# A change to a kernel

A Trainium2 kernel in raw Bass. Each change is traced through the code before it is run; then its result is given, and at the end why.

## The inputs

From the reference program:

~~~python
D_MODEL = 1024
BATCH = 1
SEQ = 256
DEPTH = 2
DEC_BATCH = 8
DEC_SEQ = 4
PAST_LEN = 1024
PAGE_SIZE = 128
C_CONV = 512
CONV_W = 31
N_HEADS = 8
N_KV = 2
HG = N_HEADS // N_KV
HEAD_DIM = 64
CMP_LEN = 32
CMP_STRIDE = 16
CMP_HID = 64
SLC_BLK = 64
N_SEL = 16
WINDOW = 512
ROPE_THETA = 10000.0
WIN_QBLK = 128
SLC_QBLK = 64
D_FF = ((-(-8 * D_MODEL // 3) + 255) // 256) * 256
ALPHA = (2.0 * DEPTH) ** 0.25
BETA = (8.0 * DEPTH) ** -0.25
LN_EPS = 1e-5
MASK_VALUE = -1e30
FORCE_SCORE = 1e4
KV_W = N_KV * HEAD_DIM
SPLIT_SIZES = (C_CONV, C_CONV, N_HEADS * HEAD_DIM, KV_W, KV_W, KV_W, KV_W, KV_W, KV_W, 3 * N_HEADS, D_MODEL, D_MODEL)
D_IN = sum(SPLIT_SIZES)
SCALE = HEAD_DIM ** -0.5
kernel_name = 'hybrid_conformer_nsa_decode_step'
~~~

The reference program's inputs, by name, type and shape:

~~~text
x_prompt: float32 [1, 256, 1024]
x_sample: float32 [8, 4, 1024]
cache_cmp_k: float32 [2, 80, 128, 2, 64]
cache_cmp_v: float32 [2, 80, 128, 2, 64]
cache_slc_k: float32 [2, 80, 128, 2, 64]
cache_slc_v: float32 [2, 80, 128, 2, 64]
state_win_k: float32 [2, 8, 512, 2, 64]
state_win_v: float32 [2, 8, 512, 2, 64]
state_conv: float32 [2, 8, 30, 512]
page_table: int32 [8, 8]
w_in: float32 [2, 1024, 4376]
cmp_pe_k: float32 [2, 32, 64]
cmp_w1_k: float32 [2, 32, 64, 64]
cmp_w2_k: float32 [2, 64, 64]
cmp_pe_v: float32 [2, 32, 64]
cmp_w1_v: float32 [2, 32, 64, 64]
cmp_w2_v: float32 [2, 64, 64]
conv_w: float32 [2, 31, 512]
conv_b: float32 [2, 512]
conv_ln_g: float32 [2, 512]
conv_ln_b: float32 [2, 512]
w_conv_out: float32 [2, 512, 1024]
w_attn_out: float32 [2, 512, 1024]
w_o: float32 [2, 1024, 1024]
ln1_g: float32 [2, 1024]
ln1_b: float32 [2, 1024]
w_gate: float32 [2, 1024, 2816]
w_up: float32 [2, 1024, 2816]
w_down: float32 [2, 2816, 1024]
ln2_g: float32 [2, 1024]
ln2_b: float32 [2, 1024]
~~~

## The kernel

This version passes the check below. Parts that the changes do not touch are left out, as marked.

~~~python
from contextlib import ExitStack
import numpy as np
import concourse.bass as bass
from concourse import mybir
F32 = mybir.dt.float32
F32R = mybir.dt.float32r
I32 = mybir.dt.int32
ALU = mybir.AluOpType
ACT = mybir.ActivationFunctionType
AX = mybir.AxisListType.X
P = 128
DEPTH, D_MODEL, SEQ, DEC_B, DEC_T = 2, 1024, 256, 8, 4
TOK = SEQ + DEC_B * DEC_T
TOKX = TOK + 2
# ... lines 15 to 21 left out
ALPHA = (2.0 * DEPTH) ** 0.25
# ... lines 23 to 26 left out
KD = D_MODEL // P
# ... lines 28 to 31 left out
PAGES = PAST // PAGE
# ... lines 33 to 41 left out
O_WO = O_MIX + 2 * KD
O_GU = O_WO + KD
O_DOWN = O_GU + 2 * KF
OUTS = O_DOWN + KD
SLOTS = 3
PAIRS = 3
AHEAD = SLOTS + PAIRS
EARLY = 18
FIRST_GU = CH_IN + CH_MIX + CH_WO
LEAD = EARLY + PAIRS
# ... lines 52 to 54 left out
for _n, _w in [("conv_w", KC * CONV_W), ("conv_b", KC), ("cg", KC), ("cb", KC), ("g1", KD), ("b1", KD), ("g2", KD),
               ("b2", KD), ("nsa", KD * 24), ("pek", 16), ("pev", 16)]:
    SMALL[_n] = slice(_at, _at + _w)
# ... lines 58 to 61 left out
for _n, _w in [("ident", P), ("turn", P), ("mean_c", P), ("group", P), ("cos", TOK), ("sin", TOK),
               ("causal", 2 * P), ("cmp_mask", HALF * 16), ("seen", HALF), ("new_mask", 2 * NEW), ("win_mask", 4),
               ("head", 8), ("spread", 2 * P), ("own_kv", 2), ("block", 14), ("masked", 14)]:
    CONST[_n] = slice(_at, _at + _w)
# ... lines 66 to 110 left out
def decoder_kernel(nc, xT, consts, page_table, weights, small, w1, w2, cmp_pages, slc_pages, win, past_u,
                   yT, kv_out, p_conv_out, s_conv_out, win_out):
    with ExitStack() as ctx:
        def tile(name, *free):
            return ctx.enter_context(nc.sbuf_tensor(name, [P] + list(free), F32))
        class Signal:
            def __init__(self, name, per_layer, unit=1, ahead=True):
                self.ahead = ahead
                self.sem, self.per_layer, self.unit, self.name = ctx.enter_context(nc.semaphore(name)), per_layer, unit, name
                self.count = 0
            def __call__(self, layer, k):
                assert (-self.per_layer if self.ahead else 0) < k <= self.per_layer, (self.name, k)
                return self.sem, layer * (self.per_layer * self.unit) + (self.per_layer * self.ahead + k) * self.unit
            def up(self, instruction):
                self.count += 1
                instruction.then_inc(self.sem, self.unit)
                return self.count
            def begin(self, eng):
                eng.sem_inc(self.sem, self.per_layer * self.unit)
            def end(self):
                assert self.count == self.per_layer, (self.name, self.count, self.per_layer)
        x_hi = ctx.enter_context(nc.sbuf_tensor("x_hi", [P, KD, TOKX], F32R))
        x_lo = ctx.enter_context(nc.sbuf_tensor("x_lo", [P, KD, TOKX], F32R))
# ... lines 134 to 143 left out
        resv = res[:, :].rearrange("p (k t) -> p k t", k=KD)
# ... lines 145 to 152 left out
        nsa_hi = ctx.enter_context(nc.sbuf_tensor("nsa_hi", [P, KD, 24], F32R))
        nsa_lo = ctx.enter_context(nc.sbuf_tensor("nsa_lo", [P, KD, 24], F32R))
# ... lines 155 to 200 left out
        w_hi = ctx.enter_context(nc.sbuf_tensor("w_hi", [P, PAIRS, 8, P], F32R))
        w_lo = ctx.enter_context(nc.sbuf_tensor("w_lo", [P, PAIRS, 8, P], F32R))
# ... lines 203 to 206 left out
        table = ctx.enter_context(nc.sbuf_tensor("table", [1, DEC_B * PAGES], I32))
        bank = [ctx.enter_context(nc.psum_tensor("proj%d" % i, [P, 512], F32)) for i in range(2)]
        ps_s = ctx.enter_context(nc.psum_tensor("ps_s", [P, 2, 512], F32))
        ps_w = ctx.enter_context(nc.psum_tensor("ps_w", [P, 512], F32))
        ps_t = ctx.enter_context(nc.psum_tensor("ps_t", [P, 2, 512], F32))
        ps_o = ctx.enter_context(nc.psum_tensor("ps_o", [P, 512], F32))
# ... lines 213 to 236 left out
        small_in = Signal("small_in", 3, 16)
# ... lines 238 to 287 left out
        x_ready = Signal("x_ready", 2 * KD)
# ... lines 289 to 303 left out
        x_lo_ready = Signal("x_lo_ready", 3 * KD)
# ... lines 305 to 308 left out
        conv_lo_ready = Signal("conv_lo_ready", 1)
        attn_lo_ready = Signal("attn_lo_ready", 2)
        pool_order = Signal("pool_order", POOL_ORDER)
        lo_ready = Signal("lo_ready", CHUNKS)
        conv_s_ready = Signal("conv_s_ready", 1)
        conv_act = Signal("conv_act", 1)
        spread_read = Signal("spread_read", 1)
        gneg1 = Signal("gneg1", 2)
        gimp = Signal("gimp", 2)
        gneg2 = Signal("gneg2", 2)
        gp_ready = Signal("gp_ready", 2)
        gpt_dve = Signal("gpt_dve", 2)
        gcopy_ready = Signal("gcopy_ready", 2)
        go_ready = Signal("go_ready", 2)
        us_read = Signal("us_read", 8)
        uneg = Signal("uneg", 8)
        up_ready = Signal("up_ready", 8)
        uo_ready = Signal("uo_ready", 8)
        mixed_ready = Signal("mixed_ready", KD)
# ... lines 328 to 334 stand in the diff
        carrier_pe = ctx.enter_context(nc.semaphore("carrier_pe"))
        carrier_act = ctx.enter_context(nc.semaphore("carrier_act"))
        carrier_sp = ctx.enter_context(nc.semaphore("carrier_sp"))
        y_stored = ctx.enter_context(nc.semaphore("y_stored"))
        def last_out(j):
            if j < CH_IN:
                return j
            j -= CH_IN
            if j < CH_MIX:
                return O_MIX + 2 * j + 1
            j -= CH_MIX
            if j < CH_WO:
                return O_WO + j
            j -= CH_WO
            if j < CH_GU:
                return O_GU + j
            j -= CH_GU
# ... lines 352 to 359 left out
                return out_done, last_out(j) + 1
            return down_used, n + 1 - sum((8 * m + 8) % KF == 0 for m in range(n))
        def page_user(i):
            return (h_done, i + 2) if i < 4 else (gpv_done, (i - 4) // 2 + 1)
        def block_shifted(layer, which, c):
            if c <= SEED:
                return shifted(layer, 3 * which + min(c // 2, 2) + 1)
            o = (O_WO, O_DOWN)[which] + c
            return out_read[o % 2](layer, o // 2 + 1)
        def turn_of(i):
            return (i + 1) % 5
        def half_of(i):
            return 1 if i == 4 else i % 2
        def layers(eng):
            return eng.Fori(0, DEPTH)
        block = ctx.enter_context(nc.Block())
        @block.sync
# ... lines 377 to 385 stand in the diff
            def load_chunk(layer, j, source=None):
                slot = j % SLOTS
                user, back = before(j, CHUNKS, SLOTS)
                sp.wait_ge(*lo_ready(layer, user + 1 - back * CHUNKS))
                chunk_in[slot].up(sp.dma_start(wch[:, slot], weights[bass.ds(layer if source is None else source, 1), j].rearrange(
                    "a p (k n) -> p (a k) n", k=8)))
            def read_numbers(i, first=0, n=2 * PAGES):
                return [sp.value_load(table[0:1, bass.ds((i % 4) * 2 * PAGES + j, 1)], min_val=0, max_val=POOL - 1)
                        for j in range(first, first + n)]
            def load_pages(layer, i, first=0, n=2 * PAGES, numbers=None):
                slot = i % PG_SLOTS
                source = cmp_pages if i < 4 else slc_pages
                if numbers is None:
                    numbers = read_numbers(i, first, n)
                if first == 0:
                    user, back = before(i, 8, PG_SLOTS)
                    sig, count = page_user(user)
                    wait_alone(*sig(layer, count - back * sig.per_layer))
                for j, page in zip(range(first, first + n), numbers):
                    sp.dma_start(pg[:, slot, bass.ds(j, 1)], source[bass.ds(layer, 1), bass.ds(page, 1)].rearrange(
                        "a b p n -> p (a b) n")).then_inc(pages_in[slot].sem, 16)
            def load_window(layer, gr, rows=range(DEC_B // 2)):
                if rows[0] == 0:
                    wait_alone(*gpv_done(layer, gr))
                    wait_alone(*win_stored(layer, gr))
                for b in rows:
                    sp.dma_start(wn[:, b:b + 1], win[bass.ds(layer, 1), 4 * gr + b:4 * gr + b + 1].rearrange(
                        "a b p n -> p (a b) n")).then_inc(win_in.sem, 16)
            def load_past(layer):
                wait_alone(*conv_s_ready(layer, 0))
                wait_alone(*conv_stored(layer, 0))
                past_in.up(sp.dma_start(u_s[:], past_u[bass.ds(layer, 1)].rearrange("a p c b t -> p (a c) b t")))
# ... lines 418 to 428 stand in the diff
                    if EARLY - 2 * PAGES <= j < EARLY:
                        n = j - (EARLY - 2 * PAGES)
                        if first:
                            load_pages(layer, n // PAGES, 2 * n % (2 * PAGES), 2)
                        else:
                            load_pages(layer, 1, n, 1)
                if first:
                    load_window(layer, 0)
            def body(layer, more):
                numbers = {3: read_numbers(3)}
                for j in range(LEAD, CHUNKS):
                    load_chunk(layer, j)
                    if j == EARLY + AHEAD - 2:
                        numbers[4] = read_numbers(4)
                    if j == EARLY + AHEAD - 1:
                        load_pages(layer, 3, numbers=numbers[3])
                        load_pages(layer, 4, numbers=numbers[4])
# ... lines 446 to 450 left out
                    if 0 <= n < 4:
                        load_window(layer, 1, [n])
                    n = j - (EARLY + AHEAD + 5)
                    if 0 <= n < 4:
                        load_pages(layer, 7, 4 * n, 4)
                    n = j - (CHUNKS - CH_DOWN - CH_GU) - 1
                    if more and 0 <= n < 2 * PAGES:
                        load_pages(layer + 1, 0, n, 1)
                    if more and 0 <= n - 2 * PAGES < 8 and n % 2 == 0:
                        load_window(layer + 1, 0, [(n - 2 * PAGES) // 2])
                    if more and n == 2 * PAGES + 8:
                        load_past(layer + 1)
            lead(0, True)
            with sp.Fori(0, DEPTH - 1) as layer:
                body(layer, True)
                lead(layer + 1, False)
# ... lines 467 to 475 stand in the diff
        @block.gpsimd
        def _(pool):
            for sig in (pool_order, lo_ready, conv_s_ready, half_centered):
                sig.begin(pool)
            pool.dma_start(cst[:], consts).then_inc(const_in, 16)
            pool.memset(u_p[:, :, 0:TAIL], 0.0)
            pool.memset(qs_raw[:], 0.0)
            pool.memset(qs_rot[:], 0.0)
            pool.memset(v_misc[:], 0.0)
            pool.memset(k_cmp[:], 0.0)
            pool.memset(drop[:], 0.0)
            pool.memset(kp_cmp[:], 0.0)
            pool.memset(eps[:], EPS).then_inc(zeroed, 1)
            def low_part(layer, n):
                pool.wait_ge(*hi_ready(layer, n + 1))
                raw = wch[:, n % SLOTS].rearrange("p k n -> p (k n)")
                hi = w_hi[:, n % PAIRS].rearrange("p k n -> p (k n)")
                lo = w_lo[:, n % PAIRS].rearrange("p k n -> p (k n)")
                for part in range(4):
                    cols = slice(2 * part * P, 2 * (part + 1) * P)
                    last = nc.gpsimd.tensor_tensor(lo[:, cols], raw[:, cols], hi[:, cols].bitcast(F32), ALU.subtract)
                lo_ready.up(last)
            for n in range(PAIRS):
                low_part(0, n)
            lo_ready.count = 0
            with layers(pool) as layer:
                for n in range(PAIRS, EARLY + PAIRS):
                    low_part(layer, n)
                pool.wait_ge(*out_read[1](layer, KC))
                pool.wait_ge(*small_in(layer, 3))
# ... lines 506 to 516 left out
                def center_half():
                    pool.wait_ge(*mean_copied(layer, 2))
                    for c in range(SEED, KD, 2):
                        two = resv[:, c:c + 2]
                        half_centered.up(nc.gpsimd.tensor_tensor(two, two, mean_sb.unsqueeze(1).broadcast_to([P, 2, TOK]), ALU.subtract))
                for n in range(EARLY + PAIRS, CHUNKS):
                    low_part(layer, n)
                for n in range(PAIRS):
                    low_part(layer + 1, n)
                    if n == PAIRS - 2:
                        center_half()
                pool.sem_inc(pool_order.sem, POOL_ORDER - pool_order.count)
                pool_order.count = POOL_ORDER
            for sig in (pool_order, lo_ready, conv_s_ready, half_centered):
                sig.end()
        @block.tensor
        def _(pe):
            mm = nc.tensor.matmul
# ... lines 535 to 541 stand in the diff
                state["out"] += 1
                pe.wait_ge(*out_read[o % 2](layer, o // 2))
                return bank[o % 2][:, 0:TOKX if O_GU <= o < O_DOWN else TOK]
            def project_x(layer, o, j, first):
                x = (mix_hi, mix_lo) if O_WO <= o < O_GU else (x_hi, x_lo)
                n = TOKX if O_GU <= o < O_DOWN else TOK
                ps = start_out(layer, o)
                pe.wait_ge(*lo_ready(layer, j + 1))
                hi, lo = w_hi[:, j % PAIRS], w_lo[:, j % PAIRS]
                for kb in range(KD):
                    if first is not None:
                        pe.wait_ge(*x_lo_ready(layer, first + kb + 1))
                    if o in (EARLY - 2, EARLY - 1):
                        compress_rows(layer, o - (EARLY - 2), kb)
                    mm(ps, hi[:, kb], x[0][:, kb, 0:n], start=kb == 0, stop=False)
                    mm(ps, lo[:, kb], x[0][:, kb, 0:n], start=False, stop=False)
                    last = mm(ps, hi[:, kb], x[1][:, kb, 0:n], start=False, stop=kb == KD - 1)
                    if first == -KD and kb < KD - 1:
                        for _ in range(STEADY["block"]):
                            mm(ps_m[:, 0:TOK], hi[:, kb], x_hi[:, kb, 0:TOK], start=True, stop=True)
# ... lines 562 to 564 left out
            def down(layer, n):
                ps = start_out(layer, O_DOWN + n)
                for kb in range(KF):
# ... lines 568 to 573 left out
                    hi, lo = w_hi[:, j % PAIRS, blk % 8], w_lo[:, j % PAIRS, blk % 8]
# ... lines 575 to 580 left out
            def branch_out(layer, n):
# ... lines 582 to 585 left out
                for kb in range(4):
                    if n == KD and kb in (0, 3):
                        pe.wait_ge(*attn_lo_ready(layer, 1 + kb // 3))
                    hi, lo = w_hi[:, j % PAIRS, 4 * (n % 2) + kb], w_lo[:, j % PAIRS, 4 * (n % 2) + kb]
# ... lines 590 to 609 left out
            def features_end(layer, which, step):
# ... lines 611 to 615 left out
                if step == 1:
# ... lines 617 to 619 left out
                    stat_done.up(mm(mean_ps, k("mean_c"), resv[:, KD - 1], start=False, stop=True))
# ... lines 621 to 645 left out
            def second(layer, i):
# ... lines 647 to 650 left out
                pe.sem_inc(carrier_pe, 1)
# ... lines 652 to 665 left out
            def unit_scores(layer, u):
# ... lines 667 to 673 left out
                for g in range(2):
                    rows = slice(64 * g, 64 * g + 64)
                    toks = slice(t * P, t * P + P)
# ... lines 677 to 709 left out
            def group_scores(layer, gr):
# ... lines 711 to 722 left out
                for b in range(4):
# ... lines 724 to 726 left out
                    slot, first = pages_of(gr, b)
                    for h in range(2):
                        mm(ps_s[32 * b:32 * b + 32, h, :], qs_rot[:, 4 * gr + b], pg[:, slot, first + 4 * h:first + 4 * h + 4, 0:P],
# ... lines 730 to 747 left out
            def group_values(layer, gr):
# ... lines 749 to 752 left out
                for i in range(13):
                    for b in range(4):
                        slot, first = pages_of(gr, b)
                        if i < 8:
                            v = pg[:, slot, first + i, P:2 * P]
# ... lines 758 to 766 left out
            with layers(pe) as layer:
# ... lines 768 to 772 left out
                for kb in range(KD):
                    dst = ps_o[0:24, 0:TOK]
                    mm(dst, nsa_hi[:, kb], x_hi[:, kb, 0:TOK], start=kb == 0, stop=False)
                    mm(dst, nsa_lo[:, kb], x_hi[:, kb, 0:TOK], start=False, stop=False)
                    last = mm(dst, nsa_hi[:, kb], x_lo[:, kb, 0:TOK], start=False, stop=kb == KD - 1)
# ... lines 778 to 856 left out
                    if n == SEED:
                        features_seed(layer, 0)
                for n in range(2 * KF):
                    project_x(layer, O_GU + n, FIRST_GU + n, KD if n == 0 else None)
                for n in range(KD):
                    down(layer, n)
                    if n == SEED:
                        features_seed(layer, 1)
                for step in range(3):
                    features_end(layer, 1, step)
                keep_busy(STEADY["norm"])
            for sig in (out_done, down_used, gates_turned, gout_turned, gates_done, turned, v_turned, h_done, w2_done, stat_done, spread_done, gm_done, gs_done,
                        gsum_done, gt_done, gpv_done, us_done, ut_done, upv_done):
                sig.end()
        @block.scalar
        def _(act):
            owned = (act_order, conv_hi_ready, attn_hi_ready, hid_hi_ready, gates_act, hi_ready, x_hi_ready, gates_read, xc_ready, v_ready, h1_ready, hsq_ready, hth_ready, cmp_ready, squared, mean_squared, mean_copied, sd_ready,
# ... lines 874 to 882 stand in the diff
                act.wait_ge(*chunk_in[n % SLOTS](layer, n // SLOTS + 1))
                signal, count = last_use(user)
                act.wait_ge(*signal(layer, count - back * signal.per_layer))
                hi_ready.up(nc.scalar.activation(w_hi[:, n % PAIRS].rearrange("p k n -> p (k n)"),
                                                 wch[:, n % SLOTS].rearrange("p k n -> p (k n)"), ACT.Copy))
            def do(out, in_, func, sig=None, wait=True, **kw):
                i = nc.scalar.activation(out, in_, func, **kw)
                sig = sig or act_order
                n = sig.up(i)
                if wait:
                    act.wait_ge(*sig(now["layer"], n))
            def read_out(o, out, func, wait=False, **kw):
                act.wait_ge(*out_done(now["layer"], o + 1))
                i = nc.scalar.activation(out, bank[o % 2][:, 0:TOK], func, **kw)
                i.then_inc(out_read[o % 2].sem, 1)
            def h1_copy(layer, i):
                act.wait_ge(*h_done(layer, turn_of(i) + 1))
# ... lines 900 to 943 left out
            def conv_squares(layer):
                for part in range(2):
                    cols = slice(2 * part * TOK, 2 * (part + 1) * TOK)
# ... lines 947 to 951 left out
            def features_square(layer, which, n):
                act.wait_ge(*block_shifted(layer, which, 2 * n if n < 2 else n + 2))
                if n < 2:
                    do((sqv[:, 0:2], second_squares)[n], resv[:, 2 * n:2 * n + 2], ACT.Square, squared, wait=False)
                else:
                    do((third_squares[:, 0], third_squares[:, 1], sqv[:, KD - 2], sqv[:, KD - 1])[n - 2], resv[:, n + 2], ACT.Square,
                       squared, wait=False)
            def features_high(layer, c):
                do(x_hi[:, c, 0:TOK], resv[:, c], ACT.Copy, x_hi_ready, wait=False, scale=s("g1")[:, c:c + 1])
# ... lines 961 to 998 left out
                    do(v, v, ACT.Exp, wait=False, bias=top[:, 1:2], accum_out=total[:, 1:2])
                    v = res[:, C_WIN:C_CMP]
                    do(v, v, ACT.Exp, gexp2, bias=top[:, 2:3], accum_out=total[:, 2:3])
                else:
                    act.wait_ge(*gt_done(layer, gr + 1))
                    act.wait_ge(*upv_done(layer, 4 * gr))
                    if gr == 0:
                        act.wait_ge(*conv_lo_ready(layer, 1))
                    do(sq[:, 0:1024], ps_s[:].rearrange("p a n -> p (a n)"), ACT.Copy, gpt_act)
            def load_page(layer, i, j):
                slot = i % PG_SLOTS
                if j == 0:
                    user, back = before(i, 8, PG_SLOTS)
                    sig, count = page_user(user)
                    act.wait_ge(*sig(layer, count - back * sig.per_layer))
                    act.sem_inc(carrier_act, 1)
# ... lines 1015 to 1021 stand in the diff
            with layers(act) as layer:
                now["layer"] = layer
                between = iter(range(EARLY, O_MIX + KD))
                def fill_out():
                    o = next(between)
                    if o >= O_MIX:
                        if o % 2:
                            high_part(layer, CH_IN + (o - O_MIX) // 2 + PAIRS)
                        return
                    dst = gate_a[:, o - 18] if o < 26 else gate_b[:, o - 26]
                    read_out(o, dst, ACT.Tanh, scale=0.5)
                    high_part(layer, o + PAIRS)
                def chunk_read(o):
                    high_part(layer, o + PAIRS)
                    if EARLY - 2 * PAGES <= o:
                        load_page(layer, 2, o - (EARLY - 2 * PAGES))
# ... lines 1038 to 1076 left out
                act.dma_start(kv_out[bass.ds(layer, 1)].rearrange("a p c t -> p (a c) t"), kv[:]).then_inc(kv_stored.sem, 16)
# ... lines 1078 to 1083 left out
                act.dma_start(p_conv_out[bass.ds(layer, 1)].rearrange("a p c t -> p (a c) t"), u_p[:, :, SEQ:SEQ + TAIL]).then_inc(conv_stored.sem, 16)
                act.dma_start(s_conv_out[bass.ds(layer, 1)].rearrange("a p c b t -> p (a c) b t"), u_s[:]).then_inc(conv_stored.sem, 16)
# ... lines 1086 to 1093 left out
                def window_out(gr):
                    act.wait_ge(*win_in(layer, gr + 1))
                    act.dma_start(win_out[bass.ds(layer, 1), 4 * gr:4 * gr + 4].rearrange("a b p n -> p (a b) n"), wn[:]).then_inc(win_stored.sem, 16)
# ... lines 1097 to 1102 left out
                for at, (kind, n) in enumerate(JOBS):
# ... lines 1104 to 1123 left out
                    if (kind, n) in (("u", 5), ("u", 7)):
                        blocks = slice(0, 3) if n == 5 else slice(3, 4)
                        act.wait_ge(*uo_ready(layer, n + 1))
                        do(attn_hi[:, blocks], attn[:, blocks], ACT.Copy, attn_hi_ready, wait=False)
                for which in range(2):
                    if which == 0:
                        act.wait_ge(*x_sum(layer, 1))
                        do(res[:], res[:], ACT.Copy, ax_ready, scale=ALPHA)
                        for c in range(KD):
                            act.wait_ge(*mixed_ready(layer, c + 1))
                            do(mix_hi[:, c], gate_a[:, c], ACT.Copy, x_hi_ready, wait=False)
                            if c % 2:
                                high_part(layer, CH_IN + (KD + c) // 2 + PAIRS)
                        for n in range(KD - 1):
                            high_part(layer, CH_IN + CH_MIX + PAIRS + n)
# ... lines 1139 to 1151 left out
                        high_part(layer, CH_IN + CH_MIX + PAIRS + KD - 1)
                        do(warm[:], eps[:, 0:1], ACT.Tanh, wait=False)
                    else:
                        for i in range(KF):
# ... lines 1156 to 1160 left out
                            high_part(layer, FIRST_GU + 2 * i + PAIRS)
                            high_part(layer, FIRST_GU + 2 * i + PAIRS + 1)
                            if 2 <= i < 2 + KD:
                                c = i - 2
                                act.wait_ge(*normed(layer, 3 + c // 2))
                                do(resv[:, c], resv[:, c], ACT.Identity, x_ready, scale=alpha_gb[:, c:c + 1],
                                   bias=alpha_gb[:, KD + c:KD + c + 1], wait=False)
                            act.wait_ge(*hid_ready(layer, i + 1))
                            do(hid_hi[:, i], product_ps, ACT.Copy, hid_hi_ready, wait=False)
                        do(warm[:], eps[:, 0:1], ACT.Sqrt, wait=False)
                        n = SEED
                        for c in range(CH_DOWN - 1):
                            if n < KD - 1 and 8 * c + 7 >= KF * (n + 1) + 8:
                                if n == SEED:
                                    features_square(layer, 1, 0)
                                    features_square(layer, 1, 1)
                                features_square(layer, 1, n - 2)
                                n += 1
                            j = CHUNKS - CH_DOWN + PAIRS + c
                            high_part(*((layer, j) if j < CHUNKS else (layer + 1, j - CHUNKS)))
# ... lines 1181 to 1186 stand in the diff
                                act.wait_ge(*normed(layer, 7 + c // 2))
                            do(resv[:, c], resv[:, c], ACT.Identity, x_ready, scale=gn[:, c:c + 1], bias=bn[:, c:c + 1], wait=False)
                            if c:
                                act.wait_ge(*x_ready(layer, KD + c))
                                do(x_hi[:, c - 1, 0:TOK], resv[:, c - 1], ACT.Copy, x_hi_ready, wait=False)
# ... lines 1192 to 1198 stand in the diff
                sig.end()
        @block.vector
        def _(dve):
            v = nc.vector
# ... lines 1203 to 1212 stand in the diff
                sig = sig or dve_order
                n = sig.up(i)
                if wait:
                    dve.wait_ge(*sig(now["layer"], n))
            def read_out(o, i, wait=True):
                i.then_inc(out_read[o % 2].sem, 1)
                if wait:
                    dve.wait_ge(*out_read[o % 2](now["layer"], o // 2 + 1))
            def convolve(n):
                for _ in range(n):
                    c, tap = next(now["taps"])
                    so_far, in_ = tap_ps[:, c % 2], u_p[:, c, tap:tap + SEQ]
                    out = conv[:, c, 0:SEQ] if tap == CONV_W - 1 else so_far
                    if tap or c >= 2:
                        dve.wait_ge(*dve_order(now["layer"], now["tap_at"][c if tap else c - 2]))
                    if tap:
                        i = v.scalar_tensor_tensor(out=out, in0=in_, scalar=conv_w[:, c, tap:tap + 1], in1=so_far, op0=ALU.mult, op1=ALU.add)
# ... lines 1230 to 1277 left out
            def conv_center(layer):
                dve.wait_ge(*stat_done(layer, 1))
                for part in range(2):
                    two = conv[:, 2 * part:2 * part + 2]
                    do(v.tensor_tensor(two, two, conv_mean.unsqueeze(1).broadcast_to([P, 2, TOK]), ALU.subtract), centered, wait=False)
# ... lines 1283 to 1290 left out
            def features_in(layer, which, low):
                first = (O_WO, O_DOWN)[which]
                def shift(blocks, sig=None):
                    two = resv[:, blocks]
                    do(v.tensor_tensor(two, two, seed_ps.unsqueeze(1).broadcast_to([P, 2, TOK]), ALU.subtract), sig, wait=False)
                def squares_in(of, n, sig=None):
                    dve.wait_ge(*squared(layer, 2 + 6 * which + n))
                    do(v.tensor_tensor(sqv[:, 0:2], sqv[:, 0:2], of, ALU.add), sig)
                for n in range(KD):
                    o = first + n
                    dve.wait_ge(*out_done(layer, o + 1))
                    read_out(o, v.scalar_tensor_tensor(out=resv[:, n], in0=bank[o % 2][:, 0:TOK], scalar=0.5, in1=resv[:, n],
                                                       op0=ALU.mult, op1=ALU.add))
                    if n == 1:
                        do(v.tensor_tensor(sum_ps, resv[:, 0], resv[:, 1], ALU.add))
                    if n == 2:
                        do(v.tensor_tensor(sum_ps, sum_ps, resv[:, 2], ALU.add))
                    if n == 3:
                        do(v.tensor_tensor(sums, sum_ps, resv[:, 3], ALU.add), sum_ready)
                    if n == SEED:
                        dve.wait_ge(*stat_done(layer, 3 * which + 3))
                        shift(slice(0, 2), shifted)
                        shift(slice(2, 4), shifted)
                        shift(slice(4, 6), shifted)
                        shift(slice(6, 8))
                        dve.wait_ge(*dve_order(layer, dve_order.count))
                    if n == 5:
                        do(v.tensor_tensor(sum_ps, resv[:, 4], resv[:, 5], ALU.add))
# ... lines 1319 to 1321 left out
                    if n == 6:
                        do(v.tensor_tensor(sums, sum_ps, resv[:, 6], ALU.add), sum_ready)
# ... lines 1324 to 1328 left out
            def take_variance(layer, which, out):
                dve.wait_ge(*mean_copied(layer, which + 1))
                dve.wait_ge(*stat_done(layer, 3 * which + 5))
                do(v.scalar_tensor_tensor(out=out, in0=square_ps, scalar=0.5, in1=sqv[:, 0], op0=ALU.mult, op1=ALU.subtract), var_ready)
            def center(c):
                two = resv[:, c:c + 2]
                do(v.scalar_tensor_tensor(out=two, in0=mean_ps.unsqueeze(1).broadcast_to([P, 2, TOK]), scalar=-0.5, in1=two,
                                          op0=ALU.mult, op1=ALU.add))
            def features_norm(layer, low):
# ... lines 1338 to 1341 left out
                scale(resv[:, 0:2])
                center(2)
                scale(resv[:, 2:4])
# ... lines 1345 to 1347 left out
                scale(resv[:, 4:6])
                low(2)
                dve.wait_ge(*half_centered(layer, 2))
                scale(resv[:, 6:8])
# ... lines 1352 to 1392 left out
            def group_first(layer, gr):
# ... lines 1394 to 1406 left out
                def every4(first):
                    return res[:, C_CMP + first:C_CMP + first + 53:4]
# ... lines 1409 to 1435 left out
                dve.wait_ge(*gt_done(layer, gr + 1))
                dve.wait_ge(*upv_done(layer, 4 * gr))
                do(v.tensor_copy(sq[:, 1024:1536], ps_w[:, :]), wait=False)
                do(v.tensor_copy(sq[:, 1536:1664], ps_m[:, 0:P]), gpt_dve)
            def group_copy(layer, gr):
                dve.wait_ge(*gpv_done(layer, gr + 1))
                do(v.tensor_copy(group_rows, ps_o[:, 0:P]), gcopy_ready)
            def group_out(layer, gr):
                if gr == 0:
                    dve.wait_ge(*conv_stored(layer, 2))
                dve.wait_ge(*gout_turned(layer, gr + 1))
                for g in range(2):
                    rows = slice(64 * g, 64 * g + 64)
                    src = ps_o[rows, P:2 * P].rearrange("p (b g h t) -> p g b h t", b=4, g=2, h=HG)[:, g]
                    first = SEQ + 16 * gr
                    dst = attn[rows, :, first:first + 16].rearrange("p h (b t) -> p b h t", b=4)
                    do(v.tensor_copy(dst, src), go_ready if g else None)
# ... lines 1453 to 1459 stand in the diff
                    su = sig_u[:, c % 2]
                    do(v.tensor_scalar(su, su, 0.5, 0.5, ALU.mult, ALU.add))
                    o = 2 * c + 1
                    dve.wait_ge(*out_done(layer, o + 1))
                    do(v.tensor_tensor(u_p[:, c, TAIL:TAIL + SEQ], bank[1][:, 0:SEQ], su[:, 0:SEQ], ALU.mult), wait=False)
                    read_out(o, v.tensor_tensor(u_s[:, c, :, TAIL:], bank[1][:, SEQ:TOK].rearrange("p (b t) -> p b t", b=DEC_B),
                                                su[:, SEQ:TOK].rearrange("p (b t) -> p b t", b=DEC_B), ALU.mult))
# ... lines 1467 to 1472 stand in the diff
                do(v.tensor_copy(nsa_hi[:], nsa_f))
                do(v.tensor_tensor(nsa_lo[:], nsa_f, nsa_hi[:].bitcast(F32), ALU.subtract), nsa_ready)
                do(v.tensor_scalar(half_gb[:], sm[:, SMALL["cg"].start:SMALL["cb"].stop], 0.5, None, ALU.mult))
                do(v.tensor_scalar(alpha_gb[:], sm[:, SMALL["g1"].start:SMALL["b1"].stop], ALPHA, None, ALU.mult))
                g1, b1 = s("g1").unsqueeze(2), s("b1").unsqueeze(2)
                do(v.tensor_scalar(x_hi[:, :, TOK:TOK + 1], g1, -1.0, None, ALU.mult), wait=False)
                do(v.tensor_copy(x_hi[:, :, TOK + 1:TOKX], b1))
# ... lines 1480 to 1486 stand in the diff
                take_u(3)
                convolve(26)
                dve.wait_ge(const_in, 16)
                dve.wait_ge(*gates_read(layer, 1))
                do(v.tensor_scalar(gates[:], gates[:], 0.5, 0.5, ALU.mult, ALU.add))
                for t in range(HALF):
                    gc = gates[:, t].rearrange("p (h n) -> p h n", n=3)[:, :, 0]
                    do(v.tensor_scalar(gc, gc, k("seen")[:, t:t + 1], None, ALU.mult), wait=False)
                def rope(i):
                    src = k_raw[:, i] if i < 2 else q_raw[:, i - 2]
                    dst = kv[:, KSL + i] if i < 2 else q_rot[:, i - 2]
                    dve.wait_ge(*turned(layer, i + 1))
                    do(v.tensor_tensor(rope_t, turn_ps[i][:, 0:TOK], k("sin"), ALU.mult), wait=False)
                    do(v.tensor_tensor(dst, src, k("cos"), ALU.mult))
                    do(v.tensor_tensor(dst, dst, rope_t, ALU.add), roped)
                for i, taps in enumerate((12, 12, 8, 8)):
# ... lines 1503 to 1512 left out
                for gg in range(2):
                    rows = slice(64 * gg, 64 * gg + 64)
                    for src, dst in ((q_raw, qs_raw), (q_rot, qs_rot)):
                        for hh in range(HG):
                            i = v.tensor_copy(dst[rows, :, gg, hh], src[rows, hh, SEQ:TOK].rearrange("p (b t) -> p b t", b=DEC_B))
                            do(i, qs_ready if gg and dst is qs_rot and hh == HG - 1 else None, wait=False)
# ... lines 1519 to 1536 left out
                def low_attention(i, blocks):
                    dve.wait_ge(*attn_hi_ready(layer, i + 1))
                    do(v.tensor_tensor(attn_lo[:, blocks], attn[:, blocks], attn_hi[:, blocks].bitcast(F32), ALU.subtract), attn_lo_ready)
# ... lines 1540 to 1547 left out
                for at, (kind, n) in enumerate(JOBS):
# ... lines 1549 to 1551 left out
                    if at == 0:
                        dve.wait_ge(*conv_stored(layer, 2))
                        dve.wait_ge(*conv_hi_ready(layer, 1))
                        do(v.tensor_tensor(conv_lo[:].rearrange("p k t -> p (k t)"), swish,
                                           conv_hi[:].rearrange("p k t -> p (k t)").bitcast(F32), ALU.subtract), conv_lo_ready)
# ... lines 1557 to 1567 left out
                    if (kind, n) == ("u", 6):
                        low_attention(0, slice(0, 3))
                low_attention(1, slice(3, 4))
                dve.wait_ge(*ut_done(layer, 8))
                do(v.tensor_tensor(resv, x_hi[:, :, 0:TOK].bitcast(F32), x_lo[:, :, 0:TOK].bitcast(F32), ALU.add), x_sum)
                def low_mixed(c):
                    dve.wait_ge(*x_hi_ready(layer, c + 1))
                    do(v.tensor_tensor(mix_lo[:, c], gate_a[:, c], mix_hi[:, c].bitcast(F32), ALU.subtract), x_lo_ready, wait=False)
# ... lines 1576 to 1581 left out
                def low_shifted(c):
                    dve.wait_ge(*x_hi_ready(layer, KD + c + 1))
                    do(v.scalar_tensor_tensor(out=x_lo[:, c, 0:TOK], in0=resv[:, c], scalar=s("g1")[:, c:c + 1],
                                              in1=x_hi[:, c, 0:TOK].bitcast(F32), op0=ALU.mult, op1=ALU.subtract), x_lo_ready, wait=False)
                def low_features(c):
                    dve.wait_ge(*x_hi_ready(layer, 2 * KD + c + 1))
                    do(v.tensor_tensor(x_lo[:, c, 0:TOK], resv[:, c], x_hi[:, c, 0:TOK].bitcast(F32), ALU.subtract), x_lo_ready, wait=False)
                def low_hidden(i):
                    dve.wait_ge(*hid_hi_ready(layer, i + 1))
                    do(v.tensor_tensor(hid_lo[:, i], product_ps, hid_hi[:, i].bitcast(F32), ALU.subtract), hid_lo_ready)
# ... lines 1592 to 1599 left out
                for i in range(KF):
# ... lines 1601 to 1608 left out
                    if 1 <= i <= KD // 2:
                        two = resv[:, 2 * i - 2:2 * i]
# ... lines 1611 to 1619 left out
                dve.wait_ge(*x_ready(layer, KD))
                features_in(layer, 1, lambda c: None)
                features_norm(layer, low_features)
                dve.wait_ge(*x_lo_ready(layer, 3 * KD))
                dve.sem_inc(dve_order.sem, DVE_ORDER - dve_order.count)
                dve_order.count = DVE_ORDER
            for sig in owned:
                sig.end()
def _arrange(a):
    g = {n: np.asarray(v) for n, v in a.items()}
    x = np.concatenate([g["x_prompt"].reshape(SEQ, D_MODEL), g["x_sample"].reshape(NEW, D_MODEL)])
    xT = x.T.reshape(KD, P, TOK).transpose(1, 0, 2)
    def blocks(w):
        return w.reshape(w.shape[0] // P, P, w.shape[1] // P, P).transpose(0, 2, 1, 3)
    weights, small, w1, w2 = [], [], [], []
    for l in range(DEPTH):
# ... lines 1636 to 1641 left out
        chunks = [blocks(w_all).transpose(1, 0, 2, 3)]
        wao = g["w_attn_out"][l].reshape(2, HG, HD, D_MODEL).transpose(1, 0, 2, 3).reshape(512, D_MODEL)
        for w in (g["w_conv_out"][l], wao):
            chunks.append(blocks(w).transpose(1, 0, 2, 3).reshape(CH_MIX // 2, 8, P, P))
        chunks.append(blocks(g["w_o"][l]).transpose(1, 0, 2, 3))
        gu = np.stack([g["w_gate"][l].reshape(D_MODEL, KF, P), g["w_up"][l].reshape(D_MODEL, KF, P)], 2).reshape(D_MODEL, 2 * D_FF)
        chunks.append(blocks(gu).transpose(1, 0, 2, 3))
        chunks.append(blocks(g["w_down"][l]).transpose(1, 0, 2, 3).reshape(CH_DOWN, 8, P, P))
# ... lines 1650 to 1661 left out
    def cmp_layout(c):
        return c.reshape(DEPTH, POOL, 8, 8, 2, 2, HD).transpose(0, 1, 4, 6, 3, 5, 2).reshape(DEPTH, POOL, P, P)
    cmp_pages = np.concatenate([cmp_layout(g["cache_cmp_k"]), cmp_layout(g["cache_cmp_v"])], axis=3)
    k_t = g["cache_slc_k"].reshape(DEPTH, POOL, PAGE, P).transpose(0, 1, 3, 2)
    slc_pages = np.concatenate([k_t, g["cache_slc_v"].reshape(DEPTH, POOL, PAGE, P)], axis=3)
    win_k = g["state_win_k"].reshape(DEPTH, DEC_B, WINDOW, P).transpose(0, 1, 3, 2)
    win_v = g["state_win_v"].reshape(DEPTH, DEC_B, P, WINDOW)
    past = g["state_conv"].transpose(0, 3, 1, 2).reshape(DEPTH, KC, P, DEC_B, TAIL).transpose(0, 2, 1, 3, 4)
    past = np.pad(past, ((0, 0),) * 4 + ((0, DEC_T),))
    out = dict(xT=xT, consts=make_constants(), page_table=g["page_table"].reshape(1, -1), weights=np.stack(weights),
# ... lines 1672 to 1674 left out
_OUTS = {"yT": (P, KD, TOK), "kv_out": (DEPTH, P, 6, TOK), "p_conv_out": (DEPTH, P, KC, TAIL),
         "s_conv_out": (DEPTH, P, KC, DEC_B, TAIL + DEC_T), "win_out": (DEPTH, DEC_B, P, 2 * WINDOW)}
def _restore(r):
    y = r["yT"].transpose(1, 0, 2).reshape(D_MODEL, TOK).T
    kv = r["kv_out"].transpose(0, 2, 3, 1)
    prompt = kv[:, :, :SEQ].reshape(DEPTH, 6, 1, SEQ, N_KV, HD)
    sample = kv[:, :, SEQ:].reshape(DEPTH, 6, DEC_B, DEC_T, N_KV, HD)
    p_conv = r["p_conv_out"].transpose(0, 3, 2, 1).reshape(DEPTH, 1, TAIL, C_CONV)
    s_conv = r["s_conv_out"][..., DEC_T:].transpose(0, 3, 4, 2, 1).reshape(DEPTH, DEC_B, TAIL, C_CONV)
    wk = r["win_out"][..., :WINDOW].transpose(0, 1, 3, 2).reshape(DEPTH, DEC_B, WINDOW, N_KV, HD)
    wv = r["win_out"][..., WINDOW:].reshape(DEPTH, DEC_B, WINDOW, N_KV, HD)
# ... lines 1686 to 1700 left out
~~~

## The check

Each version is built for the chip and then run in the instruction-level simulator with its race detector on. The run must end, and the outputs must be finite and agree with the reference within bounds. A version can fail by a data race, a semaphore race, a deadlock, NaN or inf, wrong values, a read of memory that it has not written, or a refusal by the build. The simulator fills memory that was never written with NaN and refuses most reads of bytes that still belong to an earlier tile.

## Change 1, to the kernel above

~~~diff
--- before.py
+++ after.py
@@ -328,7 +328,6 @@
         half_centered = Signal("half_centered", 2)
         x_in = ctx.enter_context(nc.semaphore("x_in"))
         first_hi = ctx.enter_context(nc.semaphore("first_hi"))
-        first_lo = ctx.enter_context(nc.semaphore("first_lo"))
         const_in = ctx.enter_context(nc.semaphore("const_in"))
         table_in = ctx.enter_context(nc.semaphore("table_in"))
         zeroed = ctx.enter_context(nc.semaphore("zeroed"))
@@ -377,9 +376,6 @@
         def _(sp):
             for sig in chunk_in + [small_in]:
                 sig.begin(sp)
-            sp.dma_start(resv, xT).then_inc(x_in, 16)
-            sp.dma_start(table[:], page_table).then_inc(table_in, 16)
-            sp.wait_ge(table_in, 16)
             def wait_alone(sem, value):
                 sp.wait_ge(sem, value)
                 sp.sem_inc(carrier_sp, 1)
@@ -418,11 +414,17 @@
             def lead(layer, first):
                 for j in range(LEAD):
                     load_chunk(layer, j)
+                    if j == 0 and first:
+                        for half in range(2):
+                            blocks = slice(half * KD // 2, (half + 1) * KD // 2)
+                            sp.dma_start(resv[:, blocks], xT[:, blocks]).then_inc(x_in, 16)
                     if j == SLOTS - 1:
                         wait_alone(*x_ready(layer, 0))
                         small_in.up(sp.dma_start(sm[:], small[bass.ds(layer, 1)].rearrange("a p n -> p (a n)")))
                         if first:
+                            sp.dma_start(table[:], page_table).then_inc(table_in, 16)
                             load_past(layer)
+                            sp.wait_ge(table_in, 16)
                     if j == SLOTS:
                         small_in.up(sp.dma_start(w1_sb, w1[bass.ds(layer, 1)].rearrange("a p b (c w) -> p (a b) c w", c=KD)))
                         small_in.up(sp.dma_start(w2_sb[0:64], w2[bass.ds(layer, 1)].rearrange("a e c d -> e (a c) d")))
@@ -467,9 +469,10 @@
             body(DEPTH - 1, False)
             for j in range(PAIRS):
                 load_chunk(DEPTH, j, DEPTH - 1)
-            sp.wait_ge(*x_ready(DEPTH - 1, 2 * KD))
-            sp.dma_start(yT, resv).then_inc(y_stored, 16)
-            sp.wait_ge(y_stored, 16)
+            for c in range(0, KD, 2):
+                sp.wait_ge(*x_ready(DEPTH - 1, KD + c + 2))
+                sp.dma_start(yT[:, c:c + 2], resv[:, c:c + 2]).then_inc(y_stored, 16)
+            sp.wait_ge(y_stored, 16 * KD // 2)
             sp.wait_ge(*kv_stored(DEPTH - 1, 1))
             sp.wait_ge(*conv_stored(DEPTH - 1, 2))
             sp.wait_ge(*win_stored(DEPTH - 1, 2))
@@ -535,7 +538,6 @@
             for sig in (out_done, down_used, gates_turned, gout_turned, gates_done, turned, v_turned, h_done, w2_done, stat_done, spread_done, gm_done, gs_done,
                         gsum_done, gt_done, gpv_done, us_done, ut_done, upv_done):
                 sig.begin(pe)
-            pe.wait_ge(first_lo, KD)
             state = {"out": 0}
             def start_out(layer, o):
                 assert o == state["out"]
@@ -874,9 +876,9 @@
                      swish_ready, gexp1, gwin_ready, gexp2, gpt_act, uexp, upt_ready, ax_ready, x_ready, ffn_tanh)
             for sig in owned + (out_read[0], out_read[1], kv_stored, conv_stored, win_stored):
                 sig.begin(act)
-            act.wait_ge(x_in, 16)
             now = {}
-            for c in range(KD):
+            def first_high(c):
+                act.wait_ge(x_in, 16 * (1 + c // (KD // 2)))
                 nc.scalar.activation(x_hi[:, c, 0:TOK], resv[:, c], ACT.Copy).then_inc(first_hi, 1)
             def high_part(layer, n):
                 user, back = before(n, CHUNKS, PAIRS)
@@ -1015,7 +1017,10 @@
                 page = act.value_load(table[0:1, bass.ds((i % 4) * 2 * PAGES + j, 1)], min_val=0, max_val=POOL - 1)
                 act.dma_start(pg[:, slot, bass.ds(j, 1)], cmp_pages[bass.ds(layer, 1), bass.ds(page, 1)].rearrange(
                     "a b p n -> p (a b) n")).then_inc(pages_in[slot].sem, 16)
-            for n in range(PAIRS):
+            high_part(0, 0)
+            for c in range(KD):
+                first_high(c)
+            for n in range(1, PAIRS):
                 high_part(0, n)
             hi_ready.count = 0
             act.wait_ge(table_in, 16)
@@ -1181,6 +1186,7 @@
                         assert n == KD - 1
                         features_square(layer, 1, n - 2)
                         features_root(layer, 1)
+                        high_part(layer + 1, 2)
                         gn, bn = s("g2"), s("b2")
                         for c in range(KD):
                             if c % 2 == 0:
@@ -1192,7 +1198,6 @@
                         act.wait_ge(*x_ready(layer, 2 * KD))
                         do(x_hi[:, KD - 1, 0:TOK], resv[:, KD - 1], ACT.Copy, x_hi_ready, wait=True)
                         do(warm[:], eps[:, 0:1], ACT.Tanh, wait=False)
-                high_part(layer + 1, 2)
                 act.sem_inc(act_order.sem, ACT_ORDER - act_order.count)
                 act_order.count = ACT_ORDER
             for sig in owned:
@@ -1203,10 +1208,13 @@
             owned = (dve_order, conv_lo_ready, attn_lo_ready, hid_lo_ready, nsa_ready, x_lo_ready, x_sum, conv_ready, roped, qs_ready, hs_ready, hin_ready, hg_ready, centered, shifted, var_ready, sum_ready, square_sum_ready, normed, conv_act, gate_normed, hid_ready,
                      spread_read, gneg1, gimp, gneg2, gp_ready, gpt_dve, gcopy_ready, go_ready, us_read, uneg, up_ready, uo_ready, mixed_ready)
             for sig in owned:
-                sig.begin(dve)
+                if sig is not x_lo_ready:
+                    sig.begin(dve)
+            dve.sem_inc(x_lo_ready.sem, 2 * KD)
             for c in range(KD):
+                dve.wait_ge(x_in, 16 * (1 + c // (KD // 2)))
                 dve.wait_ge(first_hi, c + 1)
-                v.tensor_tensor(x_lo[:, c, 0:TOK], resv[:, c], x_hi[:, c, 0:TOK].bitcast(F32), ALU.subtract).then_inc(first_lo, 1)
+                v.tensor_tensor(x_lo[:, c, 0:TOK], resv[:, c], x_hi[:, c, 0:TOK].bitcast(F32), ALU.subtract).then_inc(x_lo_ready.sem, 1)
             dve.wait_ge(zeroed, 1)
             now = {}
             def do(i, sig=None, wait=True):
@@ -1453,7 +1461,6 @@
             with layers(dve) as layer:
                 now["layer"] = layer
                 dve.wait_ge(*past_in(layer, 1))
-                dve.wait_ge(*small_in(layer, 3))
                 dve.wait_ge(*conv_stored(layer, 0))
                 def take_u(c):
                     dve.wait_ge(*out_read[0](layer, c + 1))
@@ -1467,6 +1474,8 @@
                 now["taps"] = iter([(c, tap) for c0 in (0, 2) for tap in range(CONV_W) for c in (c0, c0 + 1)])
                 now["tap_at"] = {}
                 take_u(0)
+                take_u(1)
+                dve.wait_ge(*small_in(layer, 3))
                 for c in range(2):
                     do(v.tensor_copy(xc[:, c, :, 32:34], pe_emb[c]), wait=False)
                 nsa_f = s("nsa").rearrange("p (c w) -> p c w", c=KD)
@@ -1480,7 +1489,6 @@
                 do(v.scalar_tensor_tensor(out=x_lo[:, :, TOK:TOK + 1], in0=g1, scalar=-1.0, in1=x_hi[:, :, TOK:TOK + 1].bitcast(F32),
                                           op0=ALU.mult, op1=ALU.subtract), wait=False)
                 do(v.tensor_tensor(x_lo[:, :, TOK + 1:TOKX], b1, x_hi[:, :, TOK + 1:TOKX].bitcast(F32), ALU.subtract), wait=False)
-                take_u(1)
                 convolve(8)
                 take_u(2)
                 convolve(10)
~~~

### Trace

1. Hunks in order.
- `first_lo` is deleted.
- SP prologue: the whole `xT` load and the `table` load with its wait leave the top.
- `lead`: after chunk 0, two half loads of `resv`, both on `x_in`. `table` now loads at `j == SLOTS - 1`, with its wait after `load_past`.
- SP tail: the `yT` store becomes four pair stores on `y_stored`.
- PE: `pe.wait_ge(first_lo, KD)` goes.
- ACT prologue: the `x_in` wait moves into `first_high(c)` with value `16 * (1 + c // (KD // 2))`, and `high_part(0, 0)` runs before it.
- ACT tail: `high_part(layer + 1, 2)` moves up behind `features_root`.
- DVE prologue: `x_lo_ready` starts with `2 * KD`, and each first `x_lo` block adds 1. A wait on `x_in` is added.
- DVE layer: the `small_in` wait moves below `take_u(1)`, which moves up.

2. `first_lo` removed. Is PE still ordered behind the first `x_lo`? `x_lo_ready` has `per_layer` 24, so `begin` gave 24. Now `sem_inc` gives 16 and the eight subtractions bring it to 24. With `first = -KD`, PE waits `x_lo_ready(0, -8 + kb + 1)`: 17 at kb 0, 21 at kb 4, 24 at kb 7. Block kb makes exactly 17 + kb, in DVE queue order. Each subtraction waits `first_hi` at c + 1, so `x_hi[:, kb]` is covered too. The Python count stays 0, and the three uses (mixed, shifted, features) give 24 for `end`. The printed part of `project_x` provides for `first == -KD`; the call for output 0 is left out.

3. `resv` halves. Shapes: `blocks` is 0:4, then 4:8, and `xT` is (128, 8, 288), so both sides match and all 128 partitions are used. The two `dma_start` calls are issued back to back, with no wait between them:
`sp.dma_start(resv[:, blocks], xT[:, blocks]).then_inc(x_in, 16)`.
For c = 0..3 ACT runs `act.wait_ge(x_in, 16)`, and for c = 4..7 it waits for 32. DVE waits the same values.

4. Does `x_in >= 16` mean that the first half has landed? The Trainium skill's DMA page says a DMA's 16 increments come separately from engines that finish independently, and that with two DMAs in flight on one semaphore the lower wait can pass early because the later DMA's increments fill the count. It asks for one semaphore per in-flight slot. Example: 15 engines post for half 0 and one fast engine posts for half 1. The value is 16, and ACT reads `resv[:, 0]` while one engine's eight partitions are still unwritten.

5. Does something else order that read? On ACT, `high_part(0, 0)` comes first and waits `chunk_in[0]`. That DMA is issued before the `resv` loads and says nothing of them. DVE's `first_hi` only follows ACT's own read. Issue from the same SP queue does not help, as the same page denies FIFO completion per issuing engine. The wait for 32 is sound, being the full total, but it comes only at c = 4. So the wait for 16 can be met by increments of two different DMAs.

6. Is that pattern already in the kernel? `chunk_in[slot]` keeps a semaphore per slot. The printed `small_in` waits ask for 3, and the DVE `conv_stored` waits for 0 or 2. In the printed lines, loads in flight together that share a semaphore are awaited by their total. The `x_in` wait for 16 differs.

7. Table. `read_numbers` first runs at j = EARLY - 16 = 2, below the `j == SLOTS - 1` block in the same trip, so `sp.wait_ge(table_in, 16)` precedes it. ACT's `value_load` follows its own `table_in` wait. ACT gets there after `high_part(0, 1)` and `(0, 2)`, whose chunks SP issues without needing ACT: `lo_ready` is begun by Pool, and `load_past` waits only for begun values. No cycle.

8. `yT` pairs. The waits are `x_ready(1, KD + c + 2)`: 10, 12, 14, 16 of 16. ACT writes `resv[:, c]` in order of c, each raising `x_ready` once, so the pair c, c+1 is complete at KD + c + 2. Later ACT and DVE work only reads that pair of `resv`. `16 * KD // 2` is 64, the sum of four DMAs, so this shared semaphore is awaited at its total and closes.

9. `high_part(layer + 1, 2)` moved up. Could it wait for something behind it? It needs chunk 2 of the next layer. SP issues that at j = 2 by `load_chunk`, above `wait_alone(*x_ready(layer, 0))`, and for the last layer above the `yT` waits. That load needs an old `lo_ready`, made by Pool before its `center_half`. It also needs the last use of the weight slot. `features_square(layer, 1, 5)` already waited for block 7 to be read from its bank, which follows the last `down` matmuls. No loop through `x_ready` appears. It sits in the `else` arm, once per layer, so `hi_ready` keeps its count.

10. `take_u(1)` before the `small_in` wait. Its printed body reads `sig_u`, `bank[1]` and `past_in`-guarded `u_s`, and nothing from `sm`. `pe_emb`, `nsa`, `conv_w` and the others are read below the new wait. Hang question: DVE now needs outputs 2 and 3 before it raises `nsa_ready`. Whether PE waits for `nsa_ready` before output 3 stands in lines 768 to 772, left out; it is not guessed at.

11. Forecast. The only fault that the printed lines establish is the partial wait `16 * (1 + c // (KD // 2))` on a semaphore shared by two DMAs in flight. It is there on every build, at the very start of the run, ahead of any other doubt. It also leaves the `resv` read unordered with its DMA, but the cause is a wait that different increments can meet, so a semaphore race is expected to be reported first. The other moved parts close, save the unseen place of the gates wait.

Verdict before the run: it fails with a semaphore race (chance of passing: 17 in 100).

### Result

The version failed with a semaphore race.

~~~text
SemaphoreRace: Activation (I-9516) waits for semaphore $200 x_in >= 16, which can be met by SP (I-66) (incremented it to 16) and also by SP (I-67) (incremented it to 32): on hardware the wait may pass after either.
~~~

## Trying a fix

Step 4 found this. I-9516 is ACT's wait in `first_high` for `x_in` >= 16; I-66 and I-67 are the two `resv` half loads, counting to 16 and 32. Each half needs its own semaphore; DVE's matching wait has the same slip.

~~~diff
--- before.py
+++ after.py
@@ -327,5 +327,5 @@
         mixed_ready = Signal("mixed_ready", KD)
         half_centered = Signal("half_centered", 2)
-        x_in = ctx.enter_context(nc.semaphore("x_in"))
+        x_in = [ctx.enter_context(nc.semaphore("x_in%d" % i)) for i in range(2)]
         first_hi = ctx.enter_context(nc.semaphore("first_hi"))
         const_in = ctx.enter_context(nc.semaphore("const_in"))
@@ -418,5 +418,5 @@
                         for half in range(2):
                             blocks = slice(half * KD // 2, (half + 1) * KD // 2)
-                            sp.dma_start(resv[:, blocks], xT[:, blocks]).then_inc(x_in, 16)
+                            sp.dma_start(resv[:, blocks], xT[:, blocks]).then_inc(x_in[half], 16)
                     if j == SLOTS - 1:
                         wait_alone(*x_ready(layer, 0))
@@ -879,5 +879,5 @@
             now = {}
             def first_high(c):
-                act.wait_ge(x_in, 16 * (1 + c // (KD // 2)))
+                act.wait_ge(x_in[c // (KD // 2)], 16)
                 nc.scalar.activation(x_hi[:, c, 0:TOK], resv[:, c], ACT.Copy).then_inc(first_hi, 1)
             def high_part(layer, n):
@@ -1213,5 +1213,5 @@
             dve.sem_inc(x_lo_ready.sem, 2 * KD)
             for c in range(KD):
-                dve.wait_ge(x_in, 16 * (1 + c // (KD // 2)))
+                dve.wait_ge(x_in[c // (KD // 2)], 16)
                 dve.wait_ge(first_hi, c + 1)
                 v.tensor_tensor(x_lo[:, c, 0:TOK], resv[:, c], x_hi[:, c, 0:TOK].bitcast(F32), ALU.subtract).then_inc(x_lo_ready.sem, 1)
~~~

Each half now raises its own semaphore to 16, so every wait is met only by the load whose blocks it guards. The added semaphore takes the place of `first_lo`, so their number is the one from before the change. The main remaining risk is a deadlock the race hid: `take_u(1)` now precedes `nsa_ready`, and the place of PE's gates wait is left out. An unseen use of `x_in` is a smaller risk. A pass is more likely than not. Chance of passing: 74 in 100.

The patched version passed the check.

The pass confirms that giving each half load its own semaphore removes the race, and that neither the hidden deadlock nor the unseen use of `x_in`, both guesses at left-out lines, showed; the patched version was not run on a chip. It cures the fault. Both halves may still be in flight together, nothing of the change is given up, and DVE's wait is mended as well. No run tested a hunk alone.

## Why change 1 failed

The rule that decides the case is in the Trainium skill's DMA page: two DMAs in flight on one semaphore can fill each other's count, so a wait below their total does not show which one has landed. Before the change the printed lines raised `x_in` by one `xT` load alone, so a wait for 16 was its full total. By that page the failing version could go wrong on a chip: ACT could copy blocks of `resv` that had not landed (not run).

The trace in hindsight. The forecast of the trace was right. Step 4 decided it, with step 3 supplying the unseparated loads and step 5 ruling out queue order and `chunk_in[0]` as protection. One clause of step 10 is false: `take_u` does not read `u_s` but writes it, as the output `u_s[:, c, :, TAIL:]`. What the step draws from it stands, since nothing in the printed body reads `sm`.

Recounted: 16 + 8 = 24 for `x_lo_ready`, waits from 17 to 24, `yT` waits 10, 12, 14, 16, and a store total of 64; all agree.

Step 9 leaned on the left-out `before` and part of `last_use`. Step 10 left one doubt, whether PE needs `nsa_ready` before output 3. The patched version keeps both moves and ran to the end, so neither hangs in the simulator.

To carry over. When one load is split into several DMAs that keep a shared semaphore, check every wait below the full total: unless each later DMA is issued only after the counted ones have completed, or only after that wait has passed, such a wait does not show which one has landed.
